# A change to a kernel

A Trainium2 kernel in raw Bass. Each change is traced through the code before it is run; then its result is given, and at the end why.

## The inputs

From the reference program:

~~~python
D_MODEL = 1024
BATCH = 1
SEQ = 512
DEPTH = 1
CHUNK = 64
Q_BLOCK = 128
ROPE_THETA = 10000.0
NORM_EPS = 1e-6
DA_HEADS = 8
DA_HEAD_DIM = 64
DA_V_DIM = 2 * DA_HEAD_DIM
DA_QK_WIDTH = DA_HEADS * 2 * DA_HEAD_DIM
DA_V_WIDTH = DA_HEADS * DA_V_DIM
ML_HEADS = 4
ML_INNER = 2 * D_MODEL
ML_HEAD_DIM = ML_INNER // ML_HEADS
ML_CONV = 4
ML_QKV_BLOCK = 4
MEM_LEN = 256
CA_HEADS = 4
CA_HEAD_DIM = D_MODEL // CA_HEADS
CA_WIDTH = CA_HEADS * CA_HEAD_DIM
N_BRANCH = 3
IN_SIZES = (DA_QK_WIDTH, DA_QK_WIDTH, DA_V_WIDTH, ML_INNER, ML_INNER, CA_WIDTH, N_BRANCH * D_MODEL)
IN_WIDTH = DA_QK_WIDTH * 2 + DA_V_WIDTH + ML_INNER * 2 + CA_WIDTH + N_BRANCH * D_MODEL
N_EXPERTS = 32
TOP_K = 4
D_FF = D_MODEL
SWIGLU_LIMIT = 7.0
SWIGLU_ALPHA = 1.702
kernel_name = 'hybrid_diffattn_mlstm_memxattn_moe_block'
~~~

The reference program's inputs, by name, type and shape:

~~~text
x: float32 [1, 512, 1024]
mem: float32 [1, 256, 1024]
attn_norm_g: float32 [1, 1024]
w_in: float32 [1, 1024, 11264]
b_gate: float32 [1, 3072]
da_q_norm_g: float32 [1, 64]
da_k_norm_g: float32 [1, 64]
da_lambda_q1: float32 [1, 64]
da_lambda_k1: float32 [1, 64]
da_lambda_q2: float32 [1, 64]
da_lambda_k2: float32 [1, 64]
da_subln_g: float32 [1, 128]
ml_conv_w: float32 [1, 4, 2048]
ml_conv_b: float32 [1, 2048]
ml_wq: float32 [1, 512, 4, 4]
ml_wk: float32 [1, 512, 4, 4]
ml_wv: float32 [1, 512, 4, 4]
ml_w_if: float32 [1, 6144, 8]
ml_b_if: float32 [1, 8]
ml_out_norm_g: float32 [1, 2048]
ml_skip: float32 [1, 2048]
mem_norm_g: float32 [1, 1024]
ca_w_kv: float32 [1, 1024, 2048]
ca_q_norm_g: float32 [1, 256]
ca_k_norm_g: float32 [1, 256]
w_branch_da: float32 [1, 1024, 1024]
w_branch_ml: float32 [1, 2048, 1024]
w_branch_ca: float32 [1, 1024, 1024]
w_out: float32 [1, 1024, 1024]
ffn_norm_g: float32 [1, 1024]
router_w: float32 [1, 1024, 32]
router_b: float32 [1, 32]
w_gate_up: float32 [1, 32, 1024, 2048]
b_gate_up: float32 [1, 32, 2048]
w_down: float32 [1, 32, 1024, 1024]
b_down: float32 [1, 32, 1024]
~~~

## The kernel

This version passes the check below. Parts that the changes do not touch are left out, as marked.

~~~python
import math
from contextlib import ExitStack
import numpy as np
import concourse.bass as bass
from concourse import mybir
F32 = mybir.dt.float32
I32 = mybir.dt.int32
R32 = mybir.dt.float32r
ALU = mybir.AluOpType
ACT = mybir.ActivationFunctionType
AX = mybir.AxisListType.X
ds = bass.ds
P = 128
D = 1024
S = 512
# ... lines 16 to 24 left out
NE, TOPK, FF = 32, 4, 1024
# ... lines 26 to 39 left out
COLS = {}
def _cols(layout):
    at = 0
    for name, n in layout:
        COLS[name] = (at, n)
        at += n
    return at
# ... lines 47 to 59 left out
class Core:
    def __init__(self, nc, ctx, A):
        self.nc, self.ctx, self.A = nc, ctx, A
# ... lines 63 to 68 left out
        self.chains = {e: nc.alloc_semaphore(f"{e}_steps") for e in ("dve", "act", "pool")}
# ... lines 70 to 73 left out
    def rounded(self, name, t, n=None, at=0):
        n = n or int(np.prod(t.shape[1:]))
        return self.nc.alloc_sbuf_tensor_at(name, [P, n], R32, offset=self.base[t.name] + 4 * at)
    def place(self, name, n, at, dt=F32, parts=P):
        t = self.nc.alloc_sbuf_tensor_at(name, [parts, n], dt, offset=at)
        self.base[t.name] = at
        return t
    def sem(self, name):
        self.sems.append(self.nc.alloc_semaphore(name))
# ... lines 83 to 87 left out
    def col(self, name, i=0, n=1):
        at = COLS[name][0]
        return self.cols[:, at + i:at + i + n]
# ... lines 91 to 101 left out
def refill(K, sp, q, i):
    sp.dma_start(K.wraw[:, i, :], K.A["w_units"][ds(q * 4 + i, 1)].rearrange("o p n -> (o p) n")).then_inc(K.s_unit[i], 16)
# ... lines 104 to 111 left out
    nc, A = K.nc, K.A
# ... lines 113 to 119 left out
    K.s_prep_lo, K.s_tab = s_lo, s_tab
# ... lines 121 to 150 left out
    K.mem_scaled, K.mem_turned = mem_scaled, mem_turned
    K.mem_hi = lambda act, k: keep_hi(act, KT + k)
    K.mem_lo = lambda dve, k: keep_lo(dve, KT + k)
# ... lines 154 to 234 left out
def stage_da(K, ctx):
    nc, A = K.nc, K.A
    sb = lambda n, s: K.sb("da_" + n, s, ctx=ctx)
    slab, s_w = K.da_slab, K.s_daw
# ... lines 239 to 273 left out
    def _(sp):
        for i in range(4):
            refill(K, sp, 0, i)
        with sp.Fori(1, NH // 2) as hp:
            for par in range(2):
                sp.wait_ge(s_proj, (hp * 2 + (par - 1)) * TT)
                sp.dma_start(slab[par][:], A["w_qkv"][ds(hp * 2 + par, 1)].rearrange("o p k n -> (o p) k n")
                             ).then_inc(s_w[par], 16)
# ... lines 282 to 414 left out
    def _(act):
# ... lines 416 to 433 left out
        def keep_y(h):
            act.wait_ge(s_yT, START + h + 1)
            y = K.y_daT[:, h * S:(h + 1) * S] if isinstance(h, int) else K.y_daT[:, ds(h * S, S)]
# ... lines 437 to 444 left out
        def slab_hi(n, par, i):
            if i == 0:
                act.wait_ge(s_w[par], 16 if isinstance(n, int) else (n - par) * 8 + 16)
# ... lines 448 to 613 left out
def stage_ca(K, ctx):
    nc, A = K.nc, K.A
# ... lines 616 to 637 left out
    K.s_ca_x, K.s_ca_y, K.s_ca_yk = s_xu, s_y, s_yk
# ... lines 639 to 848 left out
    def _(dve):
# ... lines 850 to 882 left out
        def keep_y(n):
            for j in range(4):
                dve.wait_ge(s_y, 4 * n + j + 1)
                nc.vector.tensor_copy(K.y_caT[:, ds((4 * n + j) * S, S)], yb[j % 2][:]).then_inc(s_yk, 1)
# ... lines 887 to 914 left out
def stage_ml(K, ctx):
    nc, A = K.nc, K.A
# ... lines 917 to 962 left out
    at = {what: n for n, what in enumerate(order)}
    def user(u):
        u -= QX * 4
        return at[("x", u)] if u < NX else at[("z", (u - NX) // CT, (u - NX) % CT)]
# ... lines 967 to 972 left out
    K.s_ml_pjk, K.n_ml_pj, K.s_ml_y, K.s_ml_u = s_pjk, len(order), s_y, s_u
# ... lines 974 to 988 left out
    def _(pe):
        def slot(what):
            n = at[what]
# ... lines 992 to 1045 left out
        def scores(h, j):
            if j == 0:
                pe.wait_ge(s_pjk, at[("kq", h, CT - 1)] + 1)
# ... lines 1049 to 1140 left out
    def _(act):
        def took(what):
            if at[what] < AHEAD:
                return xb[at[what]][:]
            act.wait_ge(s_pj, at[what] + 1 - AHEAD)
            return pj[at[what] % 2][:]
# ... lines 1147 to 1230 left out
    def _(pool):
# ... lines 1232 to 1247 left out
        for h in range(MLH):
# ... lines 1249 to 1258 left out
            for c in range(CT if h + 1 < MLH else 2):
                pool.wait_ge(s_u, h * CT + c + 1)
                pool.wait_ge(s_pjk, at[("z", h, c)] + 1)
# ... lines 1262 to 1265 left out
    def _(dve):
# ... lines 1267 to 1374 left out
        dve.wait_ge(s_pjk, at[("z", MLH - 1, CT - 1)] + 1)
# ... lines 1376 to 1381 left out
def stage_mix(K, ctx):
    nc, A = K.nc, K.A
# ... lines 1384 to 1396 left out
    YDA, YCA, YML, MIX = 0, 8, 16, 32
    place = {YDA: (K.y_daT[:], K.rounded("mix_da_lo", K.y_daT), yH[:, 0:KT * S]),
             YCA: (K.y_caT[:], K.rounded("mix_ca_lo", K.y_caT), yH[:, KT * S:]),
             YML: (K.xcT[:], K.rounded("mix_ml_lo", K.xcT), yH[:]),
             MIX: (mixT[:], K.rounded("mix_lo_mix", mixT), mixH[:])}
    def tile_hi(kind, k):
        src, _, hi = place[kind]
        at = ds(k * S, S)
        nc.scalar.activation(hi[:, at], src[:, at], ACT.Copy).then_inc(s_acast, 1)
    def tile_lo(dve, kind, k):
        src, lo, hi = place[kind]
        at = ds(k * S, S)
        dve.wait_ge(s_acast, kind + k + 1)
        nc.vector.tensor_tensor(lo[:, at], src[:, at], hi[:, at].bitcast(F32),
# ... lines 1411 to 1413 left out
    wxh, wxl, wx = yH[:, 0:KT * S], place[YCA][1], K.y_caT[:]
    hn = K.place("rt_hn", TT * D, K.base[yH.name] + 4 * KT * S)[:].rearrange("p (t d) -> p t d", t=TT)
    r0 = K.base[K.xcT.name]
    rt = lambda name, at, n, dt=F32, parts=P: K.place("rt_" + name, n, r0 + 4 * at, dt, parts)
    hnT = [rt(f"hnT{i}", i * D, D) for i in range(2)]
    G = [rt(f"spots{h}", at, 8 * P, R32)[:].rearrange("p (k t r) -> p k t r", k=TOPK, t=2) for h, at in enumerate((4096, 0))]
# ... lines 1420 to 1425 left out
    K.combT, K.bdn = rt("combT", 4096, S, R32, 3 * NE), rt("bdn_split", 5120, D, R32, 3 * NE)
# ... lines 1427 to 1430 left out
    top, at8, names = (rt(n, 7040 + i * 32, TT * 8, dt)[:].rearrange("p (t m) -> p t m", t=TT) for i, (n, dt) in enumerate(
# ... lines 1432 to 1435 left out
    row, rowl, ex = (rt(n, 7856 + i * 16, 16)[:].rearrange("p (k t) -> p k t", k=TOPK)
                     for i, n in enumerate(("row", "rowl", "ex")))
    ss, rs, den, tokf = (rt(n, 7904 + i * 8, m) for i, (n, m) in enumerate(
        (("ss", TT), ("rs", TT), ("den", TT), ("tokf", TT))))
    cnt, nbk, off, lim = (rt(n, 7952 + i * 8, m, parts=NE) for i, (n, m) in enumerate(
# ... lines 1441 to 1443 left out
    keys, above, seated = (rt(n, 8056 + i * NE, NE, parts=NE) for i, n in enumerate(("keys", "above", "seated")))
    key, rank, less = (rt(n, 8152 + 8 * i, 1, parts=NE) for i, n in enumerate(("key", "rank", "less")))
    (s_wx, s_xhi, s_xlo, s_c, s_ss, s_rs, s_hn, s_hd, s_tr, s_trk, s_lg, s_ind, s_pos, s_ex, s_exd, s_rw, s_oh, s_li,
     s_first, s_nb, s_off, s_cb, s_cbT, s_b1, s_bh, s_mhi, s_mlo, s_seat, s_seated, s_rg, s_tk, s_ls, s_dh, s_dl, s_ch) = (K.sem("rt_" + n) for n in (
         "out_units", "out_units_hi", "out_units_lo", "const", "sumsq", "rstd", "hn", "hn_stored", "hnT", "hnT_kept",
         "logits", "chosen", "places", "shifted", "exp", "told", "spots", "listed", "first", "blocks", "offsets",
         "shares", "sharesT", "bias_up", "bias_hi", "moe_hi", "moe_lo", "seat", "seated", "router_gain", "told_tokens",
# ... lines 1451 to 1456 left out
    wide4 = wide[:].rearrange("p (k t e) -> p k t e", k=TOPK, t=TT)
    share = K.rec[:].bitcast(F32).rearrange("p (t k f) -> p k t f", t=TT, k=TOPK)[:, :, :, 2]
    lb, pb = K.banks[0:3:2], K.banks[1:6:4]
    block = K.block
    @block.sync
    def _(sp):
        def pairs(q):
            for i in range(RING):
                sp.wait_ge(s_y if i % 2 else s_g, q * 2 + (i // 2 - 1))
                refill(K, sp, q + Q0, i)
        with sp.Fori(1, CA0 // RING + 1) as q:
            pairs(q)
        sp.wait_ge(s_y, KT)
        sp.dma_start(h1, A["x"].rearrange("(t p) d -> p t d", p=P)).then_inc(s_x, 16)
        with sp.Fori(CA0 // RING + 1, ML0 // RING + 1) as q:
            pairs(q)
        sp.wait_ge(s_y, 2 * KT)
        sp.dma_start(wx.rearrange("p (u n) -> p u n", u=4),
                     A["w_units"][4 * Q0 + OUT0 + 4:4 * Q0 + OUT0 + 8].rearrange("u p n -> p u n")).then_inc(s_wx, 16)
        with sp.Fori(0, 2) as it:
            for u in range(12):
                s = it * 4 + u // 3
                if u % 3 == 1:
                    sp.wait_ge(s_half, s + 1)
                else:
                    sp.wait_ge(s_y if u % 3 else s_g, s + (2 * KT + 1))
                refill(K, sp, *unit(it * 3 + (ML0 // RING + 1 + Q0), u))
        for dst, name in ((braw[0:NE, :], "b_gu"), (braw[NE:2 * NE, :], "b_gu"), (gf[:], "g_ffn"), (rw[:], "rw"),
                          (rbias[:], "rb"), (eb[:], "eb"), (tri[:], "tri"), (iota[:], "iota"),
                          (tokf[:], "tokf"), (lim[:], "lim"), (bdn[0:NE, :], "b_dn"), (bdn[NE:2 * NE, :], "b_dn"),
# ... lines 1487 to 1502 stand in the diff
            pe.wait_ge(K.s_wlo, q * 4 + (Q0 * 4 + i + 1))
            for k in range(KT):
                if ready is not None:
                    pe.wait_ge(s_asplit, ready + k + 1)
                w = slice(k * P, (k + 1) * P)
                x = slice((k0 + k) * S, (k0 + k + 1) * S)
                wl, xl = wlo[:, i, w], lo[:, x]
                nc.tensor.matmul(bank[:], whi[:, i, w], hi[:, x], start=(k0 + k == 0), stop=False)
                nc.tensor.matmul(bank[:], whi[:, i, w], xl, start=False, stop=False)
                mm = nc.tensor.matmul(bank[:], wl, hi[:, x], start=False, stop=(k0 + k == depth - 1))
            return mm
        def step(s, par, q, off, kind, depth, ready_y=None):
            pe.wait_ge(s_sg, START - 1 + s)
            mm = product(gb[par], *unit(q, off), xH, xL, 0, KT)
            mm.then_inc(s_g, 1)
            pe.wait_ge(s_m, START - 1 + s)
            _, lo, hi = place[kind]
            for n in range(depth // KT):
                r = None if ready_y is None or (depth > KT and n == 0) else ready_y + n * KT
                mm = product(yb[par], *unit(q, off + 1 + n), hi, lo, n * KT, depth, r)
                if n + 1 < depth // KT:
                    mm.then_inc(s_half, 1)
            mm.then_inc(s_y, 1)
        pe.wait_ge(K.s_ml_pjk, K.n_ml_pj)
        for i in range(2):
            step(i, i, 0, 2 * i, YDA, KT, YDA if i == 0 else None)
        with pe.Fori(1, KT // 2) as it:
            for i in range(2):
                step(it * 2 + i, i, it, 2 * i, YDA, KT)
        pe.wait_ge(s_asplit, YML)
# ... lines 1533 to 1540 left out
        def out(bank, t, j, wh, wl):
            for k in range(2):
                a = slice((2 * j + k) * S + t * P, (2 * j + k) * S + (t + 1) * P)
                w = slice(k * 512, (k + 1) * 512)
                ml = place[MIX][1][:, a]
# ... lines 1546 to 1639 left out
    def _(act):
        chain = Chain(act, K.chains["act"])
        def sigmoid(s, par, col):
            act.wait_ge(s_sg, START - 1 + s)
            chain(nc.scalar.activation(bg[par][:], K.col("b_gate", 0, 24)[:, ds(col, 1)], ACT.Copy))
# ... lines 1645 to 1661 left out
        act.wait_ge(s_y, 2 * KT)
        for k in range(KT, 2 * KT):
            tile_hi(YML, k)
        with act.Fori(0, 2) as it:
            for i in range(4):
                for n in range(3):
                    unit_hi(K, act, *unit(it * 3 + (ML0 // RING + Q0), 3 * i + 2 + n))
                sigmoid(it * 4 + (2 * KT + i), i % 2, it * 4 + (2 * KT + i))
                act.wait_ge(s_add, START + KT + it * 4 + (i + 1))
                tile_hi(MIX, it * 4 + i)
            chain.restart()
        for g in range(2, 4):
            unit_hi(K, act, *unit(OUT0 // RING + Q0, g))
        act.wait_ge(s_y, 3 * KT)
        act.wait_ge(s_wx, 16)
        for u in range(4):
            w = slice(u * 1024, (u + 1) * 1024)
            nc.scalar.activation(wxh[:, w], wx[:, w], ACT.Copy).then_inc(s_xhi, 1)
        act.wait_ge(s_b1, 1)
        nc.scalar.activation(K.moe_bias[0:64, :], braw[:], ACT.Copy).then_inc(s_bh, 1)
        nc.scalar.activation(bdt[NE:2 * NE, :], bdn[NE:2 * NE, :], ACT.Copy).then_inc(s_dh, 1)
        for i in (0, 2):
            nc.scalar.activation(K.bdn[i * NE:(i + 1) * NE, :], bdn[i * NE:(i + 1) * NE, :], ACT.Copy)
        def keep_hnT(t):
            act.wait_ge(s_tr, t + 1)
            if t == 1:
                act.wait_ge(s_dl, 1)
            if t >= 2:
                act.wait_ge(s_lg, t - 1)
            for i in range(2):
# ... lines 1692 to 1698 stand in the diff
            act.wait_ge(s_h, TT + t + 1)
            nc.scalar.activation(hn[:, t, :], h1[:, t, :], ACT.Square, accum_out=ss[:, t:t + 1]).then_inc(s_ss, 1)
            if 0 < t < 3:
                keep_hnT(t - 1)
            if t < 3:
                moe_hi(t)
            if t == 2:
                keep_hnT(2)
        keep_hnT(3)
        for h in range(2):
            act.wait_ge(s_ex, h + 1)
            nc.scalar.activation(ex[:, :, H[h]], ex[:, :, H[h]], ACT.Exp).then_inc(s_exd, 1)
            if h == 0:
                moe_hi(3)
        act.wait_ge(s_cbT, 1)
        nc.scalar.activation(K.combT[:], K.banks[4][0:3 * NE, :], ACT.Copy).then_inc(s_ch, 1)
    @block.gpsimd
    def _(pool):
        for used in (s_sg, s_m, s_add):
            pool.sem_inc(used, START)
        chain = Chain(pool, K.chains["pool"])
        pool.wait_ge(s_m, START + 3 * KT)
        pool.wait_ge(s_add, START + 2 * KT)
        chain(nc.gpsimd.memset(K.moe_bias[64:P, :].bitcast(F32), 0.0))
        chain(nc.gpsimd.memset(K.moe_Xg[:], 0.0))
        pool.wait_ge(s_c, CONSTS)
        rw3 = rw[:].rearrange("p (k e) -> p k e", k=KT)
        nc.gpsimd.tensor_tensor(rw3, rw3, K.col("g_ffn", 0, KT).unsqueeze(2).broadcast_to([P, KT, NE]), ALU.mult).then_inc(s_rg, 1)
        nc.gpsimd.tensor_copy(K.moe_sel[0][:], K.moe_pick[:, 0:1].broadcast_to([P, P]))
        for t in range(TT):
# ... lines 1729 to 1732 left out
        nc.gpsimd.indirect_dma_start(K.moe_Xg[:], None, K.hn_d, bass.IndirectOffsetOnAxis(ap=K.first[:, 0, 0:1], axis=0),
                                     bounds_check=S - 1, oob_is_err=False).then_inc(K.s_Xg, 16)
        pool.sem_inc(K.s_LG, 1)
# ... lines 1736 to 1743 left out
    def _(dve):
        chain = Chain(dve, K.chains["dve"])
        def combine(s, par, c, branch):
            dve.wait_ge(s_sg, START + 1 + s)
            dve.wait_ge(s_y, s + 1)
            cols = mixT[:, ds(c * S, S)]
# ... lines 1750 to 1787 left out
        def moe_lo(u):
            dve.wait_ge(s_mhi, u + 1)
            nc.vector.tensor_tensor(K.moe_lo[u][:], K.moe_raw[u][:], K.moe_hi[u][:].bitcast(F32),
# ... lines 1791 to 1846 left out
        for t in range(TT - 1):
            add(1, t)
            if t:
                moe_lo(t - 1)
# ... lines 1851 to 1872 left out
        chain(nc.vector.tensor_copy(cnt[:], K.banks[2][0:NE, 0:1]))
        chain(nc.vector.scalar_tensor_tensor(key[:], cnt[:], 64.0, tiec, ALU.mult, ALU.add))
        chain(nc.vector.tensor_scalar(above[:], keys[:], key[:], None, ALU.is_gt))
        chain(nc.vector.tensor_reduce(rank[:], above[:], AX, ALU.add))
        nc.vector.tensor_scalar(seated[:], seat, rank[:], None, ALU.is_equal).then_inc(s_seat, 1)
        chain(nc.vector.tensor_scalar(less[:], rank[:], NBIG - 0.5, float(P - NS), ALU.is_gt, ALU.mult))
        nc.vector.tensor_scalar(K.orec[:].rearrange("p (b f) -> p b f", f=2)[:, :, 1], orow, less[:], None, ALU.subtract)
        chain(nc.vector.tensor_tensor(cnt[:], cnt[:], less[:], ALU.add))
        chain(nc.vector.tensor_tensor(lim[:], cnt[:].broadcast_to([NE, 3]), lim[:], ALU.is_gt))
        nc.vector.tensor_reduce(nbk[:], lim[:], AX, ALU.add).then_inc(s_nb, 1)
        chain(nc.vector.tensor_tensor(wide4, oh, b_k(b_t(eb[:], TT), TT), ALU.mult))
        chain(nc.vector.tensor_reduce(rowl, wide4, AX, ALU.add))
        chain(nc.vector.tensor_tensor(rowl, rowl, row, ALU.add))
        nc.vector.tensor_copy(K.idx[:], rowl.rearrange("p k t -> p (k t)"))
        dve.wait_ge(s_off, 1)
        chain(nc.vector.tensor_copy(off[:], K.banks[5][0:NE, 0:1]))
        chain(nc.vector.tensor_scalar(lim[:], lim[:], -float(FAR), float(FAR), ALU.mult, ALU.add))
        for b in range(3):
            chain(nc.vector.tensor_scalar(lim[:, b:b + 1], lim[:, b:b + 1], off[:], float(b), ALU.add, ALU.add))
        nc.vector.tensor_copy(K.nover[:], K.banks[5][0:1, 8:9])
        dve.wait_ge(s_seated, 1)
        nc.vector.tensor_copy(K.order[:], K.banks[6][0:1, 0:NE])
        dve.wait_ge(s_ls, 1)
        nc.vector.tensor_copy(into(2).bitcast(F32), K.banks[7][:, 0:NE]).then_inc(s_first, 1)
        dve.wait_ge(s_ch, 1)
        nc.vector.tensor_tensor(K.combT[2 * NE:3 * NE, :], K.banks[4][2 * NE:3 * NE, :], K.combT[2 * NE:3 * NE, :].bitcast(F32),
                                ALU.subtract)
        nc.vector.tensor_copy(K.oidx[:], lim[:])
        chain.restart()
@staged
def stage_moe(K, ctx):
# ... lines 1904 to 1910 stand in the diff
    fold, onto = K.place("moe_fold", HF, b0 + 8 * FF + 8 * HF), K.place("moe_onto", NS, b0 + 8 * FF + 12 * HF)
    aTh, aTl = K.place("moe_aTh", FF, b1, R32), K.place("moe_aTl", FF, b1 + 4 * FF, R32)
    XTh = [K.place("moe_XTh0", KT * P, b1 + 8 * FF, R32), K.rounded("moe_XTh1", K.y_daT, KT * P, 0)]
    XTl = [K.place("moe_XTl0", KT * P, b1 + 12 * FF, R32), K.rounded("moe_XTl1", K.y_daT, KT * P, KT * P)]
    Xg, LG = K.moe_Xg, K.moe_LG
    sel = K.moe_sel
    h1 = K.h1.rearrange("p (t d) -> p t d", t=TT)
    LS, LO_list = (sb(n, [P, 4], I32) for n in ("LS", "LO"))
    Hb, Yb, Tb = K.banks[0:4], K.banks[4:6], K.banks[6:8]
    (s_hi, s_lo, s_use, s_LS, s_XT, s_XTh, s_XTl, s_sel, s_sg, s_cl, s_a, s_aT, s_aTh, s_aTl,
     s_ys, s_sc, s_LO, s_bd, s_h1, s_fk, s_fd, s_fc, s_yt, s_yw) = (K.sem("moe_" + n) for n in (
         "unit_hi", "unit_lo", "unit_used", "list_late", "XT", "XT_hi", "XT_lo", "bias_row",
         "silu", "up_clipped", "a", "aT", "aT_hi", "aT_lo", "y", "scattered", "over_list", "bias_down", "h1", "to_fold", "folded", "fold_const", "y_rest", "y_weighed"))
    CAPPED = ALPHA * LIMIT / (1.0 + math.exp(-ALPHA * LIMIT))
    DOWN = range(4, 8)
    B = 12 * NE + 4
    ORDER = (0, 1, 2, 3, 8, 9, 10, 11, 4, 5, 6, 7)
    LAST = (6, 7, 4, 5)
    def count(n, pos):
        if isinstance(n, int) and n == 0:
            return pos + 5 if pos < 4 else pos + 1
        if isinstance(n, int) and n == NE:
            return 12 * NE + LAST.index(pos) + 1
        return n * 12 + (pos + 1)
    def exists(n, pos):
        if isinstance(n, int) and n == 0:
            return pos not in DOWN
        if isinstance(n, int) and n == NE:
            return pos in DOWN
        return True
    def ring(n, pos):
        if isinstance(n, int) and n == 0 and pos >= 8:
            return (4, 5, 2, 3)[pos - 8]
        return pos % 6
# ... lines 1945 to 1956 stand in the diff
        elif isinstance(n, int) and n == 1 and pos in (2, 3):
            act.wait_ge(s_use, count(0, pos + 8))
        elif isinstance(n, int) and n == NE:
            act.wait_ge(s_use, count(n - 1, pos if pos >= 6 else pos + 6))
        else:
            act.wait_ge(s_use, count(n, pos - 6) if pos >= 6 else count(n - 1, pos + 6))
        nc.scalar.activation(HI[ring(n, pos)][:], RAW[pos][:], ACT.Copy).then_inc(s_hi, 1)
    def lo(dve, n, pos):
        if not exists(n, pos):
            return
        dve.wait_ge(s_hi, count(n, pos))
        nc.vector.tensor_tensor(LO[pos][:], RAW[pos][:], HI[ring(n, pos)][:].bitcast(F32),
                                ALU.subtract).then_inc(s_lo, 1)
    def unit(pe, done, pos, ring, bank, xh, xl, k0, start, stop, small=0):
        pe.wait_ge(s_lo, done)
        if small:
            for k in range(4):
                w = slice(k * HF, (k + 1) * HF)
                x = slice((k0 + k) * P, (k0 + k + 1) * P)
                nc.tensor.matmul(bank[:], xh[:, x], HI[ring][:, w], start=start and k == 0, stop=False)
                mm = nc.tensor.matmul(bank[:], xh[:, x], LO[pos][:, w], start=False, stop=stop and k == 3)
            mm.then_inc(s_use, 1)
            return
        for k in range(4):
            w = slice(k * HF, (k + 1) * HF)
            x = slice((k0 + k) * P, (k0 + k + 1) * P)
            nc.tensor.matmul(bank[:], xh[:, x], HI[ring][:, w], start=start and k == 0, stop=False)
            nc.tensor.matmul(bank[:], xh[:, x], LO[pos][:, w], start=False, stop=False)
            mm = nc.tensor.matmul(bank[:], xl[:, x], HI[ring][:, w], start=False, stop=stop and k == 3)
        mm.then_inc(s_use, 1)
    def turn_x(pe, n):
        pe.wait_ge(s_Xg, n * 16 + 16)
# ... lines 1989 to 1993 left out
    def up_half(pe, n, par, j, half, place, small=0):
# ... lines 1995 to 1999 left out
        if half == 0:
            nc.tensor.matmul(Hb[j][:], sel[par][:], K.moe_bias[:, j * HF:(j + 1) * HF], start=True, stop=False)
        done, pos, ring = place
# ... lines 2003 to 2014 left out
    def places(n, at):
        return [(count(n, at + i), at + i, ring(n, at + i)) for i in range(2)]
# ... lines 2017 to 2027 left out
    def first_half(pe):
        done, pos, ring = count(0, 0), 0, 0
        x, w = [slice(k * P, (k + 1) * P) for k in range(4)], [slice(k * HF, (k + 1) * HF) for k in range(4)]
        pe.wait_ge(s_sel, 1)
        nc.tensor.matmul(Hb[0][:], sel[0][:], K.moe_bias[:, 0:HF], start=True, stop=False)
        pe.wait_ge(s_lo, done)
        pe.wait_ge(s_XTh, 1)
        for k in range(4):
            nc.tensor.matmul(Hb[0][:], XTh[0][:, x[k]], HI[ring][:, w[k]], start=False, stop=False)
        for k in range(4):
            nc.tensor.matmul(Hb[0][:], XTh[0][:, x[k]], LO[pos][:, w[k]], start=False, stop=False)
        pe.wait_ge(s_XTl, 1)
        for k in range(4):
            mm = nc.tensor.matmul(Hb[0][:], XTl[0][:, x[k]], HI[ring][:, w[k]], start=False, stop=False)
# ... lines 2042 to 2087 left out
    def swiglu(dve, n, half, ready, small=0):
# ... lines 2089 to 2098 left out
        nc.vector.scalar_tensor_tensor(a[0:rows, half * HF:(half + 1) * HF], sg[0:rows, :], CAPPED, um[0:rows, :], ALU.min,
                                       ALU.mult).then_inc(s_a, 1)
    def keep_a_hi(act, n, half, free, small=0):
# ... lines 2102 to 2105 left out
        nc.scalar.activation(cut(aTh[:, half * HF:(half + 1) * HF]), cut(Tb[half][:]), ACT.Copy,
                             scale=1.0 / ALPHA).then_inc(s_aTh, 1)
    def keep_a_lo(dve, n, half, small=0):
        dve.wait_ge(s_aTh, n * 2 + (half + 1))
        cols = slice(half * HF, (half + 1) * HF)
# ... lines 2111 to 2137 left out
    def fetch(pool, n, entries, small=0):
# ... lines 2139 to 2141 left out
        entry(pool, LG, s_LG, n, entries)
        nc.gpsimd.indirect_dma_start(Xg[0:rows, :], None, K.hn_d,
                                     bass.IndirectOffsetOnAxis(ap=LG[0:rows, 0:1], axis=0),
                                     bounds_check=S - 1, oob_is_err=False).then_inc(s_Xg, 16)
    def bias_row(pool, n, par, e, free, small=0):
        if free is not None:
            hold(K, pool, s_use, free)
        if small:
            nc.gpsimd.memset(sel[par][:, NS:P].bitcast(F32), 0.0)
            nc.gpsimd.tensor_copy(sel[par][:, 0:NS], K.moe_pick[:, ds(e, 1)].broadcast_to([P, NS])).then_inc(s_sel, 1)
            return
        nc.gpsimd.tensor_copy(sel[par][:], K.moe_pick[:, ds(e, 1)].broadcast_to([P, P])).then_inc(s_sel, 1)
    def late(pool, n, entries, small=0, w=None):
        rows = NS if small else P
        if not (isinstance(n, int) and n == 0):
            hold(K, pool, s_sc, n * 16)
        entry(pool, LS, s_LS, n, entries)
        hold(K, pool, s_ys, n * 2 + 2)
        if small:
            nc.gpsimd.tensor_scalar(y[0:NS, 0:512], y[0:NS, 0:512], LS[0:NS, 2:3].bitcast(F32), None, ALU.mult).then_inc(s_yw, 1)
            hold(K, pool, s_yw, w)
        nc.gpsimd.indirect_dma_start(A["out"], bass.IndirectOffsetOnAxis(ap=LS[0:rows, 0:1], axis=0), y[0:rows, :], None,
                                     bounds_check=S - 1, oob_is_err=False, compute_op=ALU.add).then_inc(s_sc, 16)
    def overflow(eng, body, ready=None):
        count_ = eng.value_load(K.nover[0:1, 0:1], min_val=0, max_val=OVER)
        with eng.If(count_ > 0):
            if ready is not None:
                ready()
            with eng.Fori(0, OVER) as i:
                body(i, NE + i)
    def pair(it, turn, last=0):
        turn(it * 2 + 1, 1, True, 1, 0, 0, it * 5)
        turn(it * 2 + 2, 0, True, 0, 1, 1 - last, None, it * 5, it)
    with nc.Block(no_gpsimd_drain=True) as block:
        @block.sync
# ... lines 2177 to 2183 stand in the diff
                    load(sp, here if pos in DOWN else ahead, pos)
                    if first and pos == 3:
                        sp.wait_ge(s_h1, 2 * TT)
                        sp.dma_start(A["out"].rearrange("(t p) d -> p t d", p=P), h1).then_inc(K.s_acc, 16)
            refill(0, True)
# ... lines 2189 to 2201 stand in the diff
        @block.tensor
        def _(pe):
            def turn(n, par, more, cur=0, prev=0, nxt=0, f=None, g=None, it=None):
                def ups(j, half):
                    at = (0, 2, 8, 10)[j] + half
                    up_half(pe, n, par, j, half, (count(n, at), at, at % 6), cur)
                def downs(p):
                    half = p % 2
                    unit(pe, count(n, p), p, p % 6, Yb[p // 6], aTh, aTl, 4 * half, half == 0, half == 1, prev)
                ups(0, 0)
                if prev:
                    fold_down(pe, g + 3, Hb[3])
                ups(0, 1)
                if not prev:
                    turn_a(pe, n - 1, 1)
                ups(1, 0)
                if prev:
                    turn_a(pe, n - 1, 1)
                if cur:
                    fold_down(pe, f, Hb[0])
                ups(1, 1)
                pe.wait_ge(s_aTl, START + n * 2 - 1)
                pe.wait_ge(s_XTl, n + 1)
                downs(4)
                if cur:
                    fold_down(pe, f + 1, Hb[1])
                pe.wait_ge(s_aTl, START + n * 2)
                downs(5)
                downs(6)
                downs(7)
                turn_a(pe, n, 0)
# ... lines 2233 to 2267 left out
            def item(i, n):
                spot = [(i * 12 + (B + q + 1), p, q % 6) for q, p in enumerate(ORDER)]
# ... lines 2270 to 2277 left out
        def _(act):
# ... lines 2279 to 2316 left out
                    elif slot == 10:
                        silu(act, n, 1, count(n, 9))
                    if slot == 10 and more:
                        keep_x_hi(act, n + 1, 1 - par, nxt)
                    if slot == 11 and cur:
                        silu(act, n, 1, f + 4, 1)
                    ahead(n, slot)
            hi(act, 0, 8)
            keep_x_hi(act, 0, 0)
            hi(act, 0, 9)
            silu(act, 0, 0, count(0, 1))
            hi(act, 0, 10)
            hi(act, 0, 11)
            act.wait_ge(K.s_acc, 16)
            keep_x_hi(act, 1, 1, SMALL[0])
            keep_a_hi(act, 0, 0, None)
            for pos in range(2):
                hi(act, 1, pos)
            silu(act, 0, 1, count(0, 9))
            for pos in range(2, 5):
                hi(act, 1, pos)
            with act.Fori(0, PAIRS - 1) as it:
                pair(it, turn)
            pair(PAIRS - 1, turn, 1)
            turn(NE - 1, 1, False)
            hi(act, NE, 4)
            hi(act, NE, 5)
            keep_a_hi(act, NE - 1, 1, NE * 12 - 4)
            weigh(act, NE - 1, 1, 12 * NE + 3)
            weigh(act, NE - 1, 0, 12 * NE + 4)
            def item(i, n):
# ... lines 2348 to 2354 stand in the diff
                for half in range(2):
                    for q in range(4):
                        item_hi(4 * half + q)
                    silu(act, n, half, base + (4 * half + 2))
                for half in range(2):
                    keep_a_hi(act, n, half, base)
                for q in range(8, 12):
                    item_hi(q)
                for j in range(2):
                    weigh(act, n, j, base + (10 + 2 * j))
            overflow(act, item)
        @block.gpsimd
        def _(pool):
            pool.sem_inc(s_hi, 8)
            pool.sem_inc(s_lo, 6)
            pool.sem_inc(s_use, 4)
            pool.sem_inc(s_aT, START)
            pool.sem_inc(s_aTl, START)
            listed = lambda e: K.first[:, ds(e, 1), :]
            pool.sem_inc(s_sel, 1)
            pool.sem_inc(s_fd, 1)
            nc.gpsimd.tensor_tensor(onto[:], K.ident[:, 0:NS], K.ident[:, NS:P], ALU.add).then_inc(s_fc, 1)
            def turn(n, par, more, cur=0, prev=0, nxt=0, f=None, g=None, it=None):
                if more:
                    e = expert(pool, n + 1)
                    fetch(pool, n + 1, listed(e), nxt)
                    bias_row(pool, n + 1, 1 - par, e, n * 12, nxt)
                late(pool, n - 1, listed(expert(pool, n - 1)), prev, it + 1 if prev else None)
            def list_over():
                pool.wait_ge(K.s_fill, 32)
                for t in range(TT):
# ... lines 2386 to 2407 left out
            def item(i, n):
                e = pool.value_load(K.over_sb[0:1, ds(i * 2, 1)], min_val=0, max_val=NE - 1)
                row = pool.value_load(K.over_sb[0:1, ds(i * 2 + 1, 1)], min_val=0, max_val=NE * CAP)
                pool.dma_start(LO_list[:], K.lists[ds(row, P), :]).then_inc(s_LO, 16)
# ... lines 2412 to 2418 left out
        def _(dve):
# ... lines 2420 to 2466 left out
            def item(i, n):
                base = i * 12 + B
                def item_lo(q):
                    pos = ORDER[q]
                    dve.wait_ge(s_hi, base + (q + 1))
                    nc.vector.tensor_tensor(LO[pos][:], RAW[pos][:], HI[q % 6][:].bitcast(F32),
# ... lines 2473 to 2483 left out
def program(nc, A):
    with ExitStack() as ctx:
        K = Core(nc, ctx, A)
        K.half = K.sb("half", [P, 16])
        K.ones = K.sb("ones", [P, P])
        K.lamv = K.sb("lamv", [P, 8])
        K.over_sb, K.nover = K.sb("over_sb", [1, OVER * 2], I32), K.sb("nover", [1, 1], I32)
        K.first = K.sb("first", [P, NE, 4], I32)
        K.s_lam = K.sem("lambda")
        K.held = nc.alloc_semaphore("pool_waits")
        K.lists = nc.dram_tensor("lists", [LROWS, 4], I32, kind="Internal").ap()
        K.over = nc.dram_tensor("over", [OVER, 2], I32, kind="Internal").ap()
        K.hn_d = nc.dram_tensor("hn_d", [S, D], F32, kind="Internal").ap()
        K.y_daT = K.sb("y_daT", [P, NH * S])
        K.h1 = K.y_daT[:]
        K.order = K.sb("order", [1, NE], I32)
        K.rec, K.orec = K.sb("rec", [P, 16 * 4], I32), K.sb("orec", [NE, 3 * 2], I32)
        K.idx, K.oidx, K.moe_LG = K.sb("idx", [P, 16], I32), K.sb("oidx", [NE, 3], I32), K.sb("moe_LG", [P, 4], I32)
        K.yda_d = nc.dram_tensor("yda_d", [P, NH * S], F32, kind="Internal").ap()
        with ExitStack() as c0:
# ... lines 2504 to 2507 left out
            K.wlo = K.rounded("unit_lo", wraw)[:].rearrange("p (u n) -> p u n", u=4)
            K.s_unit = [nc.alloc_semaphore(f"unit{i}") for i in range(4)]
            K.mlcols, K.s_mlcols = K.place("mlcols", MLH * 28, K.base[K.first.name]), nc.alloc_semaphore("ml_cols")
            K.s_whi, K.s_wlo, K.s_yda = (nc.alloc_semaphore(n) for n in ("unit_hi", "unit_lo", "y_da_back"))
            with ExitStack() as c1:
                K.memH, K.memL = (K.sb(n, [P, KT, M], R32, ctx=c1) for n in ("memH", "memL"))
                with ExitStack() as c2:
                    K.da_slab = [K.sb(f"da_slab{i}", [P, KT, 384], ctx=c2) for i in range(2)]
                    K.da_shi = [K.sb(f"da_slab_hi{i}", [P, KT, 384], R32, ctx=c2) for i in range(2)]
                    K.s_daw = [nc.alloc_semaphore(f"da_slab{i}") for i in range(2)]
                    K.rope = K.sb("rope", [P, TT, 64], ctx=c2)
                    K.dag = K.sb("dag", [P, 2, 64], ctx=c2)
                    K.lam = K.sb("lam", [P, 4, DH], ctx=c2)
                    K.ropeC = K.sb("ropeC", [P, TT, 2, 64], ctx=c2)
                    K.ropeS = K.sb("ropeS", [P, TT, 2, 64], ctx=c2)
                    K.da_slo = [K.rounded(f"da_slab_lo{i}", K.da_slab[i]) for i in range(2)]
                    K.s_slab_hi, K.s_slab_lo = K.sem("da_slab_hi"), K.sem("da_slab_lo")
                    K.early = c2
                    with nc.Block(no_gpsimd_drain=True) as K.block:
                        stage_prep(K)
                        stage_da(K)
                K.forget_sems()
                shared = ExitStack()
                K.block = shared.enter_context(nc.Block(no_gpsimd_drain=True))
                stage_ca(K)
            K.xcT = K.sb("xcT", [P, 16 * S], ctx=c0)
            stage_ml(K)
            K.yH, K.mixH = K.sb("yH", [P, 16 * S], R32, ctx=c0), K.sb("mixH", [P, KT * S], R32, ctx=c0)
            K.mixT, K.sg = K.sb("mixT", [P, KT * S], ctx=c0), [K.sb(f"mix_sg{i}", [P, S], ctx=c0) for i in range(2)]
            K.mix_tmp, _ = K.sb("mix_tmp", [P, S], ctx=c0), K.sb("behind_tmp", [P, 2 * FF - S], ctx=c0)
            K.moe_bias, K.moe_pick = K.place("moe_bias", 2 * FF, K.base[K.mix_tmp.name], R32), K.sb("moe_pick", [P, NE], ctx=c0)
            K.moe_sel = [K.sb(f"moe_sel{i}", [P, P], R32, ctx=c0) for i in range(2)]
            U = 4 * (FF // 2)
# ... lines 2541 to 2551 stand in the diff
            shared.close()
            K.forget_sems()
            stage_moe(K)
def layouts(x, mem, attn_norm_g, w_in, b_gate, da_q_norm_g, da_k_norm_g, da_lambda_q1, da_lambda_k1,
            da_lambda_q2, da_lambda_k2, da_subln_g, ml_conv_w, ml_conv_b, ml_wq, ml_wk, ml_wv, ml_w_if,
            ml_b_if, ml_out_norm_g, ml_skip, mem_norm_g, ca_w_kv, ca_q_norm_g, ca_k_norm_g, w_branch_da,
            w_branch_ml, w_branch_ca, w_out, ffn_norm_g, router_w, router_b, w_gate_up, b_gate_up, w_down,
            b_down):
    def col(a):
        return np.asarray(a).reshape(-1, P).T
    def slabs(w, n):
        w = np.asarray(w)
        return np.ascontiguousarray(w.reshape(w.shape[0] // P, P, -1, n).transpose(2, 1, 0, 3))
    w = np.asarray(w_in)[0]
    q, k, v, mx, mz, cq, gt = np.split(w, np.cumsum([D, D, D, MLI, MLI, D]), axis=1)
    out = {"x": np.asarray(x)[0], "mem": np.asarray(mem)[0]}
    out["cols"] = np.concatenate([
        col(attn_norm_g[0]), col(mem_norm_g[0]), col(da_subln_g[0]), col(ca_q_norm_g[0]), col(ca_k_norm_g[0]),
        col(b_gate[0]).reshape(P, 3, KT)[:, [0, 2, 1]].reshape(P, 24), col(ffn_norm_g[0])], axis=1)
    out["ident"] = np.eye(P, dtype=np.float32)
    half = DH // 2
    inv = np.float32(10000.0) ** (-(np.arange(half, dtype=np.float32) * np.float32(2.0 / DH)))
    ang = np.arange(S, dtype=np.float32)[:, None] * inv[None, :]
    rope = np.concatenate([np.cos(ang), np.sin(ang)], axis=1).astype(np.float32)
    out["rope"] = rope.reshape(TT, P, 64).transpose(1, 0, 2)
    rep = lambda a: np.broadcast_to(np.asarray(a), (P,) + np.asarray(a).shape)
    out["dag"] = np.stack([rep(da_q_norm_g[0]), rep(da_k_norm_g[0])], axis=1)
    out["lam"] = np.stack([rep(a[0]) for a in (da_lambda_q1, da_lambda_q2, da_lambda_k1, da_lambda_k2)], axis=1)
    qs, ks, vs = slabs(q, P), slabs(k, P), slabs(v, P)
    out["w_qkv"] = np.concatenate([qs, ks, vs], axis=3)
    kv = np.asarray(ca_w_kv)[0]
    pieces = lambda w: slabs(w, 512).reshape(2, P, 4, 2 * 512).transpose(0, 2, 1, 3)
    units = [np.stack([pieces(kv[:, :D]), pieces(cq), pieces(kv[:, D:])], axis=1).reshape(-1, P, KT * P),
             slabs(mx, P).reshape(-1, P, KT * P), slabs(mz, P).reshape(-1, P, KT * P)]
    wb = np.stack([np.asarray(a)[0].reshape(16, 32, 4, 4) for a in (ml_wq, ml_wk, ml_wv)])
    out["w_blocks"] = wb.reshape(3, 16, P, 4).transpose(2, 0, 1, 3)
# ... lines 2588 to 2590 left out
    full = full.reshape(3, 16, P, P)
    out["blocks_qk"] = full[0:2].transpose(3, 0, 1, 2)
    out["blocks_v"] = full[2].transpose(1, 0, 2)
    wi = np.asarray(ml_w_if)[0].reshape(3, 16, 32, 4, 8)
    wi = np.broadcast_to(wi[:, :, :, None], (3, 16, 32, 4, 4, 8)).reshape(3, 16, P, 4, 8)
# ... lines 2596 to 2602 left out
    out["mlcols"] = mc.reshape(P, 7, 4, 4).transpose(0, 2, 1, 3).reshape(P, MLH * 28)
    gs = slabs(gt, P).reshape(3, KT, P, KT, P)
    for g, w in ((0, w_branch_da), (2, w_branch_ca), (1, w_branch_ml)):
        b = slabs(w[0], P)
        b = b.reshape(KT, P, -1, KT, P).transpose(0, 2, 1, 3, 4)
        units.append(np.concatenate([gs[g][:, None], b], axis=1).reshape(-1, P, KT * P))
    units.append(slabs(w_out[0], 512).reshape(2, P, 4, 2, 512).transpose(0, 2, 1, 3, 4).reshape(8, P, KT * P))
    out["w_units"] = np.concatenate(units)
    out["g_ffn"], out["rb"] = rep(ffn_norm_g[0]), rep(router_b[0])
    out["rw"] = np.asarray(router_w)[0].reshape(KT, P, NE).transpose(1, 0, 2).reshape(P, KT * NE)
    out["eb"] = rep((np.arange(NE) * CAP).astype(np.float32))
    out["tri"] = np.triu(np.ones((P, P), np.float32), 1)
    tok = np.arange(S, dtype=np.int32).reshape(TT, P).T
    rec = np.zeros((P, TT, TOPK, 4), np.int32)
    rec[..., 0] = tok[:, :, None]
    rec[..., 1] = tok[:, :, None]
    out["rec"] = rec.reshape(P, TT * TOPK * 4)
    out["tokf"] = tok.astype(np.float32)
    out["iota"] = rep(np.arange(P, dtype=np.float32))
    orec = np.zeros((NE, 3, 2), np.int32)
    orec[..., 0] = np.arange(NE)[:, None]
    orec[..., 1] = np.arange(NE)[:, None] * CAP + P * np.arange(1, 4)
    out["orec"] = orec.reshape(NE, 6)
    out["ove"] = np.tile(np.array([[0, NE * CAP]], np.int32), (OVER, 1))
    seats = np.empty(NE, np.float32)
    seats[[i for i in range(NE) if not KINDS_OF[i]] + [i for i in range(NE) if KINDS_OF[i]]] = np.arange(NE)
    ties = NE - 1 - np.arange(NE) + (1 << 20) * (np.arange(NE) == 0)
    sort = np.zeros((NE, 2 * NE + 5), np.float32)
    sort[:, 0:NE], sort[:, NE:2 * NE], sort[:, 64], sort[:, 65] = ties, seats, ties, np.arange(NE)
    sort[:, 66:69] = np.arange(NE)[:, None] * CAP + P * np.arange(1, 4)
    out["sort"] = sort
    out["lim"] = np.tile(np.array([[P, 2 * P, 3 * P]], np.float32), (NE, 1))
    HF = FF // 2
    gu = np.asarray(w_gate_up)[0].reshape(NE, 2, 4, P, 2, 2, HF)
    dn = np.asarray(w_down)[0].reshape(NE, 2, 4, P, 2, HF)
    units = [gu[..., 0, 0, :], gu[..., 1, 0, :], dn[..., 0, :], dn[..., 1, :], gu[..., 0, 1, :], gu[..., 1, 1, :]]
# ... lines 2639 to 2645 stand in the diff
    pick[np.arange(2 * NE), np.arange(2 * NE) % NE] = 1.0
    out["pick"] = pick
    fill = np.zeros((LROWS, 4), np.int32)
    fill[:, 0] = FAR
    out["fill"] = fill.reshape(P, LROWS // P * 4)
    return {k: np.ascontiguousarray(a) for k, a in out.items()}
def kernel(**inputs):
    import concourse.bacc as bacc
    from concourse.bass_utils import run_bass_kernel_spmd
    nc = bacc.Bacc("TRN2", target_bir_lowering=False, num_devices=1)
    arrays = {"in_" + n: a for n, a in layouts(**inputs).items()}
    A = {n[3:]: nc.dram_tensor(n, a.shape, mybir.dt.from_np(a.dtype), kind="ExternalInput").ap()
         for n, a in arrays.items()}
    A["out"] = nc.dram_tensor("out", (S, D), F32, kind="ExternalOutput").ap()
    program(nc, A)
    r = run_bass_kernel_spmd(nc, [arrays], core_ids=[0])
    return r.results[0]["out"].reshape(1, S, D)
~~~

## The check

Each version is built for the chip and then run in the instruction-level simulator with its race detector on. The run must end, and the outputs must be finite and agree with the reference within bounds. A version can fail by a data race, a semaphore race, a deadlock, NaN or inf, wrong values, a read of memory that it has not written, or a refusal by the build. The simulator fills memory that was never written with NaN and refuses most reads of bytes that still belong to an earlier tile.

## Change 1, to the kernel above

~~~diff
--- before.py
+++ after.py
@@ -1487,16 +1487,16 @@
                           (bdn[2 * NE:3 * NE, :], "b_dn"), (K.rec[:], "rec"),
                           (K.orec[:], "orec"), (K.moe_pick[:], "pick"), (sort[:], "sort")):
             sp.dma_start(dst, A[name]).then_inc(s_c, 16)
-        for u in range(4):
-            sp.dma_start(K.moe_raw[u][:], A["w_moe"][u]).then_inc(K.s_moew[u], 16)
+        for u in range(2):
+            sp.dma_start(K.moe_two[u][:], A["w_moe"][u]).then_inc(K.s_moew[u], 16)
         sp.dma_start(K.lists.rearrange("(p r) f -> p (r f)", p=P), A["fill"]).then_inc(K.s_fill, 16)
         sp.dma_start(K.over, A["ove"]).then_inc(K.s_fill, 16)
         for t in range(TT):
             sp.wait_ge(s_hn, t + 1)
             sp.dma_start(K.hn_d[t * P:(t + 1) * P, :], hn[:, t, :]).then_inc(s_hd, 16)
-        for u in (8, 9, 10, 11, 4, 5, 6, 7):
+        for u in (4, 5, 2, 3):
             sp.wait_ge(s_o, 2 * TT)
-            sp.dma_start(K.moe_raw[u][:], A["w_moe"][u]).then_inc(K.s_moew[u], 16)
+            sp.dma_start(K.moe_two[u][:], A["w_moe"][u]).then_inc(K.s_moew[u], 16)
     @block.tensor
     def _(pe):
         def product(bank, q, i, hi, lo, k0, depth, ready=None):
@@ -1692,7 +1692,7 @@
                 op = nc.scalar.activation(hnT[t % 2][:, i * 512:(i + 1) * 512], K.banks[4 + t % 2 * 2 + i][:], ACT.Copy)
             op.then_inc(s_trk, 1)
         def moe_hi(u):
-            act.wait_ge(K.s_moew[u], 16)
+            act.wait_ge(K.s_moew[u // 2], 16)
             act.wait_ge(s_o, TT)
             nc.scalar.activation(K.moe_hi[u][:], K.moe_raw[u][:], ACT.Copy).then_inc(s_mhi, 1)
         for t in range(TT):
@@ -1904,7 +1904,7 @@
     nc, A = K.nc, K.A
     sb = lambda n, s, dt=F32: K.sb("moe_" + n, s, dt, ctx=ctx)
     HF, U = FF // 2, 4 * (FF // 2)
-    RAW, LO, HI, s_w, s_LG, s_Xg = K.moe_raw, K.moe_lo, K.moe_hi, K.s_moew, K.s_LG, K.s_Xg
+    RAW, TWO, LO, HI, s_w, s_LG, s_Xg = K.moe_raw, K.moe_two, K.moe_lo, K.moe_hi, K.s_moew, K.s_LG, K.s_Xg
     b0, b1 = K.base[K.xcT.name] + 4 * 2 * U, K.base[K.yH.name] + 4 * KT * S
     a, y = K.place("moe_a", FF, b0), K.place("moe_y", D, b0 + 4 * FF)
     um, sg = K.place("moe_um", HF, b0 + 8 * FF), K.place("moe_sg", HF, b0 + 8 * FF + 4 * HF)
@@ -1945,12 +1945,12 @@
     def expert(eng, n):
         return eng.value_load(K.order[0:1, ds(n, 1)], min_val=0, max_val=NE - 1)
     def load(sp, e, pos):
-        sp.dma_start(RAW[pos][:], A["w_moe"][ds(e * 12 + pos, 1)].rearrange("o p n -> (o p) n")
-                     ).then_inc(s_w[pos], 16)
+        sp.dma_start(TWO[pos // 2][:], A["w_moe"][ds(e * 6 + pos // 2, 1)].rearrange("o p n -> (o p) n")
+                     ).then_inc(s_w[pos // 2], 16)
     def hi(act, n, pos):
         if not exists(n, pos):
             return
-        act.wait_ge(s_w[pos], n * 16 if pos in DOWN else n * 16 + 16)
+        act.wait_ge(s_w[pos // 2], n * 16 if pos in DOWN else n * 16 + 16)
         if isinstance(n, int) and n == 0:
             if pos in (10, 11):
                 act.wait_ge(s_use, count(0, pos - 8))
@@ -2177,7 +2177,7 @@
         def _(sp):
             def refill(n, first=False):
                 here, ahead = None if first else expert(sp, n), expert(sp, n + 1)
-                for pos in range(12):
+                for pos in range(1, 12, 2):
                     if first and pos in DOWN:
                         continue
                     sp.wait_ge(s_use, count(n, pos))
@@ -2189,13 +2189,13 @@
             with sp.Fori(1, NE - 1) as n:
                 refill(n)
             here = expert(sp, NE - 1)
-            for pos in DOWN:
+            for pos in DOWN[1::2]:
                 sp.wait_ge(s_use, count(NE - 1, pos))
                 load(sp, here, pos)
             def item(i, n):
                 e = sp.value_load(K.over_sb[0:1, ds(i * 2, 1)], min_val=0, max_val=NE - 1)
                 sp.wait_ge(s_use, i * 12 + B)
-                for pos in ORDER:
+                for pos in ORDER[0::2]:
                     load(sp, e, pos)
             overflow(sp, item, lambda: sp.wait_ge(K.s_ov, 20 * 16))
             sp.wait_ge(s_sc, 16 * NE)
@@ -2348,7 +2348,7 @@
                 base = i * 12 + B
                 def item_hi(q):
                     pos = ORDER[q]
-                    act.wait_ge(s_w[pos], n * 16 + 16)
+                    act.wait_ge(s_w[pos // 2], n * 16 + 16)
                     act.wait_ge(s_use, base + (q - 5 if q >= 6 else 0))
                     nc.scalar.activation(HI[q % 6][:], RAW[pos][:], ACT.Copy).then_inc(s_hi, 1)
                 keep_x_hi(act, n, 0)
@@ -2541,11 +2541,12 @@
             homes = [K.base[K.xnH.name] + 4 * U * j for j in range(4)] + [K.base[K.mixH.name] + 4 * U * j for j in range(4)] + \
                     [K.base[K.y_caT.name] + 4 * U * j for j in range(2)] + [K.base[K.yH.name] + 4 * U * j for j in range(2)]
             K.moe_raw = [K.place(f"moe_raw{j}", U, at) for j, at in enumerate(homes)]
+            K.moe_two = [K.place(f"moe_two{j}", 2 * U, at) for j, at in enumerate(homes[0::2])]
             K.moe_lo = [K.rounded(f"moe_lo{j}", K.moe_raw[j]) for j in range(12)]
             homes = [K.base[wraw.name] + 4 * U * j for j in range(4)] + [K.base[K.xcT.name] + 4 * U * j for j in range(2)]
             K.moe_hi = [K.place(f"moe_hi{j}", U, at, R32) for j, at in enumerate(homes)]
             K.moe_Xg = K.place("moe_Xg", D, K.base[K.sg[0].name])
-            K.s_moew = [nc.alloc_semaphore(f"moe_unit{j}") for j in range(12)]
+            K.s_moew = [nc.alloc_semaphore(f"moe_two{j}") for j in range(6)]
             K.s_acc, K.s_fill, K.s_ov, K.s_LG, K.s_Xg = (nc.alloc_semaphore(n) for n in (
                 "moe_acc", "lists_empty", "over_listed", "moe_list", "moe_gathered"))
             stage_mix(K)
@@ -2639,7 +2640,7 @@
     moe = np.empty((NE, 6, 2, P, 4, HF), np.float32)
     for i, w in enumerate(units):
         moe[:, i] = w.transpose(0, 1, 3, 2, 4)
-    out["w_moe"] = moe.reshape(NE * 12, P, 4 * HF)
+    out["w_moe"] = moe.reshape(NE * 6, 2, P, 4 * HF).transpose(0, 2, 1, 3).reshape(NE * 6, P, 8 * HF)
     out["b_gu"] = np.asarray(b_gate_up)[0].reshape(NE, 2, 2, HF).transpose(0, 2, 1, 3).reshape(NE, 2 * FF)
     out["b_dn"] = np.asarray(b_down)[0]
     pick = np.zeros((P, NE), np.float32)
~~~

### Trace

1. The hunks, in order.
- Mix SP, early loads: four DMAs into `moe_raw[0..3]` become two into `moe_two[0..1]`, on `s_moew[0..1]`.
- Mix SP, late loads: `(8, 9, 10, 11, 4, 5, 6, 7)` becomes pairs `(4, 5, 2, 3)`, each behind `s_o >= 2 * TT`.
- `moe_hi`: waits on `s_moew[u // 2]`.
- `stage_moe`: binds `TWO`.
- `load`: writes `TWO[pos // 2]` from row `e * 6 + pos // 2`, increments `s_w[pos // 2]`. `hi` waits on `s_w[pos // 2]`.
- `refill`: `range(1, 12, 2)`.
- Tail: `DOWN[1::2]`. Overflow SP: `ORDER[0::2]`.
- `item_hi`: `s_w[pos // 2]`.
- `program`: `moe_two`, six tensors of `2 * U` at `homes[0::2]`; six semaphores in place of twelve.
- `layouts`: `w_moe` becomes `[NE * 6, P, 8 * HF]`.

2. Addresses. HF = 512, U = 2048 fp32 = 8192 bytes. `homes` holds xnH+0, 8192, 16384, 24576; the same four offsets in mixH; y_caT+0, 8192; yH+0, 8192. `homes[0::2]` picks xnH+0, xnH+16384, mixH+0, mixH+16384, y_caT+0, yH+0. Each `moe_two[j]` spans 16384 bytes, exactly `moe_raw[2j]` then `moe_raw[2j+1]`. No pair straddles two parent tensors. `place` takes a fixed offset, so SBUF use does not grow.

3. Layout. `moe` is `[NE, 6, 2, P, 4, HF]`; old unit u of expert e was group u // 2, half u % 2. The new reshape `(NE*6, 2, P, 2048)`, transposed to `(NE*6, P, 2, 2048)`, puts half 0 in columns 0..2047 and half 1 in 2048..4095 of each partition row. Half 1 therefore lands at `homes[2j] + 8192`, which is `RAW[2j+1]`. The largest row is 31*6+5 = 191, below 192. Both sides are fp32 `[128, 4096]` with contiguous rows, so the SP-issued DMA is a plain copy with no cast.

4. New name. Every DMA now writes under `moe_two*`, while ACT and DVE read `RAW[pos]`. Is `RAW` read without a write? The bytes are written first: `hi` waits on the pair's semaphore, `lo` waits on `s_hi`. The check's refusal concerns bytes still belonging to an earlier tile; these are raw fixed-address tensors, and the previous writer of the same bytes is the fresh DMA. Whether the simulator tracks ownership by name for such tensors, the Trainium skill does not say. By address, each read follows a write of all 16384 bytes.

5. Mix loads. `moe_hi(0)` and `moe_hi(1)` wait `s_moew[0] >= 16`; `moe_hi(2)` and `moe_hi(3)` wait `s_moew[1] >= 16`. One DMA is outstanding per semaphore, so 16 means the whole pair landed. The early pairs cover xnH+0..32767, the bytes the four old loads covered, at the same point in the SP stream. The late pairs 4, 5, 2, 3 cover units 8..11 and 4..7, behind the same `s_o` wait. All six semaphores stand at 16 after this stage.

6. Is a pair overwritten while its even unit is in use? `refill` now waits only on `count(n, pos)` for odd pos. `s_use` is raised by the last matmul of each `unit`. The Trainium skill, "TensorE: Matmul & The Clock Gate", states that matmuls start and end in program order. The PE order must put the even unit before the odd one.
- n = 0: `count` gives 5, 6, 7, 8 for pos 0..3 and 9..12 for pos 8..11; `s_use` is seeded with 4. SP waits 6, 8, 10, 12; the even units sit at 5, 7, 9, 11.
- n = 1: `turn` runs `ups(0,0)`, `ups(0,1)`, `ups(1,0)`, `ups(1,1)`, `downs(4..7)`, counts 13..20; the ups at 8..11 lie in lines left out, with counts 21..24. SP waits 14, 16, 18, 20, 22, 24.
- n = 30: waits 362 to 372 in steps of 2.
In every pair the even count is one below the awaited odd count. The readers of `RAW[even]` are also covered: `unit` waits `s_lo >= done`, and `lo` waits `s_hi >= count`, so the ACT copy and the DVE subtract into `LO` finished before that matmul.

7. The `first` branch. `first and pos in DOWN` skips 5 and 7, leaving pairs 0, 1, 4, 5. `if first and pos == 3` still fires since 3 is in `range(1, 12, 2)`, so the `h1` store and `s_acc` survive. `here` is None only where pos 5 and 7 are skipped.

8. Semaphore totals. Up pairs: 16 from mix, plus 16 for each refill 0..30. `hi(n, up)` waits 16n+16: n = 1 needs 32, from refill(0); n = 31 needs 512, from refill(30). Down pairs: 16 from mix, refills 1..30, and the tail. `hi(n, down)` waits 16n: n = 1 needs 16, n = 2 needs 32 from refill(1), n = 32 needs 512 from the tail. Could two DMAs share a semaphore in flight? The next load of a pair waits for the odd unit's `s_use`, which follows `hi` having seen the prior full count. At most one is outstanding, which is the condition the Trainium skill, "DMA: Bandwidth & Descriptors", sets for a count to mean landed.

9. Deadlock? `RAW[even]` for round n+1 now arrives only after the odd unit of round n is used. A cycle needs use of (n, odd) to depend on `hi(n+1, even)`. ACT is in order, so the question is how far ahead it issues. The printed waits allow six units of lead: `count(n - 1, pos + 6)` for pos < 6. `hi(n+1, 0)` waits `count(n, 6)` anyway, later than `count(n, 1)`. `hi(n+1, 4)` waits `count(n, 10)`, later than `count(n, 5)`. `hi(n+1, 10)` waits `count(n+1, 4)`, later than `count(n, 11)`. In the prologue `hi(act, 1, 0)` needs `s_use >= 6`; `count(0, 6)` = 7 is its own wait. `hi(1, 2)` needs 8 and waits `count(0, 10)` = 11. Each new dependency is implied by a wait ACT already made.

10. Tail. SP waits `count(31, 5)` = 378 for pair 2 and `count(31, 7)` = 380 for pair 3. For n = NE, `hi(32, 6)` waits `count(31, 6)` = 379 itself, but its data now needs 380. Is (31, 7) dependent on it? `hi(31, 7)` and `lo(31, 7)` have counts 380, below `count(32, 6)` = 385, so they come earlier on ACT and DVE. On PE, `downs(7)` directly follows `downs(6)` with only the `s_lo` wait between. ACT work needed before `downs(7)` is also needed before `downs(5)` and `downs(6)`. No cycle forms. `hi(32, 4)` waits `count(31, 10)` = 383, past 378.

11. Overflow. `ORDER[0::2]` = (0, 2, 8, 10, 4, 6), giving pairs 0, 1, 4, 5, 2, 3, each once. SP waits `s_use >= i * 12 + B`, with B = 388, all prior units used. Item 0 has n = 32 and waits 528 = 512 + 16 on every pair; item 1 waits 544. The counts agree.

12. Weighing. Layout, addresses, counts and cycles all close. The riskiest new access is the refill writing `RAW[even]` and `LO[even]` with no wait on that unit's own count; `sp.wait_ge(s_use, count(n, pos))` on the odd unit closes it through PE order. A residual risk is name-based ownership from step 4, which no printed line shows. The version is expected to pass.

Verdict before the run: it passes the check (chance of passing: 85 in 100).

### Result

The version read memory that it had not written, or went out of bounds.

~~~text
RuntimeError: Attempt to read data for sbuf tensor moe_raw0_5658 (id: 124) accessed memory that's potentially conflicting with
  - moe_two0_5670 (line 78, 
~~~

## Trying a fix

Step 4 named this as its open risk. The cut message refuses a read through `moe_raw0` because its bytes conflict with `moe_two0`, both placed at `homes[0]`. The repair must give `RAW` the name that the DMAs write.

~~~diff
--- before.py
+++ after.py
@@ -2541,7 +2541,7 @@
             homes = [K.base[K.xnH.name] + 4 * U * j for j in range(4)] + [K.base[K.mixH.name] + 4 * U * j for j in range(4)] + \
                     [K.base[K.y_caT.name] + 4 * U * j for j in range(2)] + [K.base[K.yH.name] + 4 * U * j for j in range(2)]
-            K.moe_raw = [K.place(f"moe_raw{j}", U, at) for j, at in enumerate(homes)]
             K.moe_two = [K.place(f"moe_two{j}", 2 * U, at) for j, at in enumerate(homes[0::2])]
-            K.moe_lo = [K.rounded(f"moe_lo{j}", K.moe_raw[j]) for j in range(12)]
+            K.moe_raw = [K.moe_two[j // 2][:, j % 2 * U:(j % 2 + 1) * U] for j in range(12)]
+            K.moe_lo = [K.rounded(f"moe_lo{j}", K.moe_two[j // 2], U, j % 2 * U) for j in range(12)]
             homes = [K.base[wraw.name] + 4 * U * j for j in range(4)] + [K.base[K.xcT.name] + 4 * U * j for j in range(2)]
             K.moe_hi = [K.place(f"moe_hi{j}", U, at, R32) for j, at in enumerate(homes)]
~~~

Every `RAW[pos]` becomes a half of the tensor its DMA wrote, and each `moe_lo` keeps its address: the base of the pair plus 0 or 8192 bytes. `unit_lo` already overlays `wraw` unit by unit, so a half overwritten by `LO` should not spoil the other. Risks are a left-out line that needs a tensor handle in `moe_raw`, and a count fault hidden so far; the printed counts close, so a pass is likelier. Chance of passing: 84 in 100.

The patched version passed the check.

The pass confirms that `RAW` can be halves of `moe_two` and that the counts close in the simulator; the patched version was not run on a chip. The patch only quiets the check: DMAs, addresses and waits stay as the failing version had them, so the program moves the same bytes. All six pair loads stay and nothing is given up. The same slip shows at no other printed place.

## Why change 1 failed

The rule comes from the message and the check's description: the simulator gives SBUF bytes to the tensor that last wrote them and refuses most reads through another tensor placed over them. Before the change `sp.dma_start(K.moe_raw[u][:], ...)` wrote under the reader's name. By the code only the checker objects: the read follows `act.wait_ge(K.s_moew[u // 2], 16)` and finds the loaded bytes (not run on a chip).

The trace in hindsight. Step 4 raised the fault, "Every DMA now writes under `moe_two*`, while ACT and DVE read `RAW[pos]`", then closed it by address. It assumed without checking that the ownership refusal spares "raw fixed-address tensors". Its remark that "the previous writer of the same bytes is the fresh DMA" describes the conflict itself, because that DMA writes another tensor.

The diff showed it before the run: all three `dma_start` lines that wrote `moe_raw` or `RAW` were redirected, so the twelve `moe_raw` tensors kept readers and had no writer. The kernel's other printed aliases hint at the rule: `LO[pos]` is written under its own name before the matmul reads it.

Step 12 is wrong to call this a risk "which no printed line shows"; the diff shows both names over the same bytes, and the check's description gives the refusal. The addresses of step 2 and the layout of step 3 hold, and the patched version relies on both.

Two sentences overreach without touching the failure. Step 9 says "Each new dependency is implied by a wait ACT already made", but `hi(32, 6)` waits 379 while its data needs 380, as step 10 finds. Step 10 says ACT work needed before `downs(7)` is also needed before `downs(5)` and `downs(6)`, but of those three only `downs(7)` needs `hi(31, 7)`.

To carry over. When a change redirects a DMA to a new tensor placed over the bytes of existing ones, list for each tensor that is still read which tensor last wrote its bytes before the read. Where that is another tensor, the simulator refuses most such reads even when addresses and waits are right; a tensor left with readers and no writer is the plainest case.
